# Fusing the first input-projection gate chunk into the norm-and-transpose stage, with the remaining chunks renumbered in the projection stage

A Trainium2 kernel in raw Bass, reviewed for correctness before it was run.

## The reference

~~~python
import jax, jax.numpy as jnp
from jax import lax
import numpy as np
D_MODEL = 1024
BATCH = 1
SEQ = 1024
DEPTH = 1
N_HEADS = 8
HEAD_DIM = 64
ATTN_WIDTH = N_HEADS * HEAD_DIM
DILATED_PATTERNS = ((128, 1), (512, 4), (2048, 16))
ATTN_BLOCK = 128
POOL_WINDOWS = (2, 4, 8, 16)
N_POOL_GROUPS = len(POOL_WINDOWS)
POOL_GROUP_DIM = 128
POOL_WIDTH = N_POOL_GROUPS * POOL_GROUP_DIM
N_BRANCHES = 2
IN_PROJ_WIDTH = 3 * ATTN_WIDTH + POOL_WIDTH + N_BRANCHES * D_MODEL
N_EXPERT_GROUPS = 4
EXPERTS_PER_GROUP = 8
N_EXPERTS = N_EXPERT_GROUPS * EXPERTS_PER_GROUP
TOP_K = 2
EXPERT_HIDDEN = 512
MOE_BLOCK = 128
RMS_EPS = 1e-6
NEG_INF = -1e30
kernel_name = "hybrid_dilated_attn_pool_hmoe"
def _rmsnorm(x, g):
    xf = x.astype(jnp.float32)
    y = xf * lax.rsqrt(jnp.mean(xf * xf, axis=-1, keepdims=True) + RMS_EPS)
    return (y * g.astype(jnp.float32)).astype(x.dtype)
def _dilated_branch(q, k, v, window, dilation):
    b_, h_, s_, e_ = q.shape
    steps = window // dilation
    span = dilation * ATTN_BLOCK
    s_pad = -(-s_ // span) * span
    n_strided = s_pad // dilation
    n_blk = n_strided // ATTN_BLOCK
    def to_blocks(t):
        t = jnp.pad(t, ((0, 0), (0, 0), (0, s_pad - s_), (0, 0)))
        t = t.reshape(b_, h_, n_strided, dilation, e_).transpose(0, 1, 3, 2, 4)
        return t.reshape(b_, h_, dilation, n_blk, ATTN_BLOCK, e_)
    def with_prev(t):
        prev = jnp.pad(t, ((0, 0), (0, 0), (0, 0), (1, 0), (0, 0), (0, 0)))[:, :, :, :-1]
        return jnp.concatenate([prev, t], axis=4)
    qb = to_blocks(q)
    kk = with_prev(to_blocks(k))
    vv = with_prev(to_blocks(v))
    s = jnp.einsum('bhcnqe,bhcnke->bhcnqk', qb, kk) * (HEAD_DIM ** -0.5)
    qi = jnp.arange(ATTN_BLOCK)[:, None]
    kj = jnp.arange(2 * ATTN_BLOCK)[None, :]
    dist = ATTN_BLOCK + qi - kj
    blk = jnp.arange(n_blk)[:, None, None]
    valid = (dist >= 0) & (dist <= steps) & (blk * ATTN_BLOCK - ATTN_BLOCK + kj >= 0)
    s = jnp.where(valid, s, NEG_INF)
    lse = jax.nn.logsumexp(s, axis=-1)
    p = jnp.exp(s - lse[..., None])
    o = jnp.einsum('bhcnqk,bhcnke->bhcnqe', p, vv)
    o = o.reshape(b_, h_, dilation, n_strided, e_).transpose(0, 1, 3, 2, 4).reshape(b_, h_, s_pad, e_)
    lse = lse.reshape(b_, h_, dilation, n_strided).transpose(0, 1, 3, 2).reshape(b_, h_, s_pad)
    return o[:, :, :s_], lse[:, :, :s_]
def _dilated_attention(q, k, v):
    outs, lses = [], []
    for window, dilation in DILATED_PATTERNS:
        o, l = _dilated_branch(q, k, v, window, dilation)
        outs.append(o)
        lses.append(l)
    wts = jax.nn.softmax(jnp.stack(lses, axis=0), axis=0)
    return jnp.einsum('gbhs,gbhse->bhse', wts, jnp.stack(outs, axis=0))
def _pool_mixer(u, w_mix, scale):
    b_, s_, _ = u.shape
    ug = u.reshape(b_, s_, N_POOL_GROUPS, POOL_GROUP_DIM).astype(jnp.float32)
    cs = jnp.cumsum(ug, axis=1)
    pos = jnp.arange(s_)
    outs = []
    for gi, w in enumerate(POOL_WINDOWS):
        c = cs[:, :, gi]
        lower = jnp.pad(c, ((0, 0), (w, 0), (0, 0)))[:, :s_]
        cnt = jnp.minimum(pos + 1, w).astype(jnp.float32)[None, :, None]
        outs.append((c - lower) / cnt - ug[:, :, gi])
    pooled = jnp.stack(outs, axis=2)
    mixed = jnp.einsum('bsgc,gcd->bsgd', pooled, w_mix.astype(jnp.float32))
    return (mixed.reshape(b_, s_, POOL_WIDTH) * scale.astype(jnp.float32)).astype(u.dtype)
def _hier_moe(h, w_rg, b_rg, w_re, b_re, w_gate, w_up, w_down):
    b_, s_, d_ = h.shape
    n_tok = b_ * s_
    hf = h.reshape(n_tok, d_)
    g_logits = jnp.dot(hf, w_rg).astype(jnp.float32) + b_rg.astype(jnp.float32)
    g_prob = jax.nn.softmax(g_logits, axis=-1)
    g_sel = jnp.argmax(g_logits, axis=-1).astype(jnp.int32)
    g_gate = jnp.take_along_axis(g_prob, g_sel[:, None], axis=1)[:, 0]
    e_logits_all = jnp.einsum('nd,gde->nge', hf, w_re).astype(jnp.float32) + b_re.astype(jnp.float32)
    e_logits = jnp.take_along_axis(e_logits_all, g_sel[:, None, None], axis=1)[:, 0]
    e_prob = jax.nn.softmax(e_logits, axis=-1)
    top_p, top_i = lax.top_k(e_prob, TOP_K)
    top_p = top_p / jnp.sum(top_p, axis=-1, keepdims=True)
    gate = g_gate[:, None] * top_p
    expert_id = g_sel[:, None] * EXPERTS_PER_GROUP + top_i.astype(jnp.int32)
    n_assign = n_tok * TOP_K
    e_flat = expert_id.reshape(n_assign)
    tok_flat = jnp.repeat(jnp.arange(n_tok, dtype=jnp.int32), TOP_K)
    w_flat = gate.reshape(n_assign)
    order = jnp.argsort(e_flat)
    e_s, tok_s, w_s = e_flat[order], tok_flat[order], w_flat[order]
    counts = jnp.bincount(e_flat, length=N_EXPERTS).astype(jnp.int32)
    start = jnp.cumsum(counts) - counts
    padded = (counts + MOE_BLOCK - 1) // MOE_BLOCK * MOE_BLOCK
    pend = jnp.cumsum(padded)
    pstart = pend - padded
    dest = pstart[e_s] + (jnp.arange(n_assign, dtype=jnp.int32) - start[e_s])
    buf_len = n_assign + N_EXPERTS * MOE_BLOCK
    n_blocks = buf_len // MOE_BLOCK
    buf_tok = jnp.full((buf_len,), n_tok, jnp.int32).at[dest].set(tok_s)
    buf_w = jnp.zeros((buf_len,), jnp.float32).at[dest].set(w_s)
    block_start = jnp.arange(n_blocks, dtype=jnp.int32) * MOE_BLOCK
    block_expert = jnp.minimum(jnp.searchsorted(pend, block_start, side='right'), N_EXPERTS - 1).astype(jnp.int32)
    x_rows = jnp.concatenate([hf, jnp.zeros((1, d_), hf.dtype)], axis=0)[buf_tok]
    x_rows = x_rows.reshape(n_blocks, MOE_BLOCK, d_)
    def expert_block(args):
        xb, e = args
        a = xb @ w_gate[e]
        bb = xb @ w_up[e]
        return (jax.nn.silu(a) * bb) @ w_down[e]
    y_rows = lax.map(expert_block, (x_rows, block_expert)).reshape(buf_len, d_)
    y = jnp.zeros((n_tok + 1, d_), jnp.float32).at[buf_tok].add(y_rows.astype(jnp.float32) * buf_w[:, None])
    return y[:n_tok].reshape(b_, s_, d_).astype(h.dtype)
def setup_inputs(seed: int = 0) -> dict:
    key = jax.random.key(seed)
    ks = jax.random.split(key, 18)
    f32 = jnp.float32
    nrm = lambda k, shape, scale: (jax.random.normal(k, shape, f32) * scale)
    return {
        "x": jax.random.normal(ks[0], (BATCH, SEQ, D_MODEL), f32),
        "norm1_g": 1.0 + nrm(ks[1], (DEPTH, D_MODEL), 0.02),
        "w_in": nrm(ks[2], (DEPTH, D_MODEL, IN_PROJ_WIDTH), D_MODEL ** -0.5),
        "q_norm_g": 1.0 + nrm(ks[3], (DEPTH, HEAD_DIM), 0.02),
        "k_norm_g": 1.0 + nrm(ks[4], (DEPTH, HEAD_DIM), 0.02),
        "w_attn_out": nrm(ks[5], (DEPTH, ATTN_WIDTH, D_MODEL), ATTN_WIDTH ** -0.5),
        "w_pool_mix": nrm(ks[6], (DEPTH, N_POOL_GROUPS, POOL_GROUP_DIM, POOL_GROUP_DIM), POOL_GROUP_DIM ** -0.5),
        "pool_scale": 1.0 + nrm(ks[7], (DEPTH, POOL_WIDTH), 0.1),
        "w_pool_out": nrm(ks[8], (DEPTH, POOL_WIDTH, D_MODEL), POOL_WIDTH ** -0.5),
        "w_o": nrm(ks[9], (DEPTH, D_MODEL, D_MODEL), D_MODEL ** -0.5),
        "norm2_g": 1.0 + nrm(ks[10], (DEPTH, D_MODEL), 0.02),
        "w_router_group": nrm(ks[11], (DEPTH, D_MODEL, N_EXPERT_GROUPS), D_MODEL ** -0.5),
        "b_router_group": nrm(ks[12], (DEPTH, N_EXPERT_GROUPS), 0.01),
        "w_router_expert": nrm(ks[13], (DEPTH, N_EXPERT_GROUPS, D_MODEL, EXPERTS_PER_GROUP), D_MODEL ** -0.5),
        "b_router_expert": nrm(ks[14], (DEPTH, N_EXPERT_GROUPS, EXPERTS_PER_GROUP), 0.01),
        "w_exp_gate": nrm(ks[15], (DEPTH, N_EXPERTS, D_MODEL, EXPERT_HIDDEN), D_MODEL ** -0.5),
        "w_exp_up": nrm(ks[16], (DEPTH, N_EXPERTS, D_MODEL, EXPERT_HIDDEN), D_MODEL ** -0.5),
        "w_exp_down": nrm(ks[17], (DEPTH, N_EXPERTS, EXPERT_HIDDEN, D_MODEL), EXPERT_HIDDEN ** -0.5),
    }
def reference(x, norm1_g, w_in, q_norm_g, k_norm_g, w_attn_out, w_pool_mix, pool_scale, w_pool_out,
              w_o, norm2_g, w_router_group, b_router_group, w_router_expert, b_router_expert,
              w_exp_gate, w_exp_up, w_exp_down):
    b_, s_, d_ = x.shape
    splits = [ATTN_WIDTH, 2 * ATTN_WIDTH, 3 * ATTN_WIDTH, 3 * ATTN_WIDTH + POOL_WIDTH,
              3 * ATTN_WIDTH + POOL_WIDTH + D_MODEL]
    for layer in range(DEPTH):
        h = _rmsnorm(x, norm1_g[layer])
        proj = h @ w_in[layer]
        q, k, v, u, gate_a, gate_p = jnp.split(proj, splits, axis=-1)
        q = _rmsnorm(q.reshape(b_, s_, N_HEADS, HEAD_DIM), q_norm_g[layer])
        k = _rmsnorm(k.reshape(b_, s_, N_HEADS, HEAD_DIM), k_norm_g[layer])
        v = v.reshape(b_, s_, N_HEADS, HEAD_DIM)
        q, k, v = (t.transpose(0, 2, 1, 3).astype(jnp.float32) for t in (q, k, v))
        attn = _dilated_attention(q, k, v).transpose(0, 2, 1, 3).reshape(b_, s_, ATTN_WIDTH).astype(x.dtype)
        y_a = attn @ w_attn_out[layer]
        y_p = _pool_mixer(u, w_pool_mix[layer], pool_scale[layer]) @ w_pool_out[layer]
        merged = jax.nn.sigmoid(gate_a) * y_a + jax.nn.sigmoid(gate_p) * y_p
        x = x + merged @ w_o[layer]
        h2 = _rmsnorm(x, norm2_g[layer])
        x = x + _hier_moe(h2, w_router_group[layer], b_router_group[layer], w_router_expert[layer],
                          b_router_expert[layer], w_exp_gate[layer], w_exp_up[layer], w_exp_down[layer])
    return x
_drawn_inputs = setup_inputs
def setup_inputs(seed=0):
    import zlib
    import numpy as np
    out = dict(_drawn_inputs(seed))
    spreads = {}
    factors = {'q_norm_g': 8.0, 'k_norm_g': 8.0, 'b_router_group': 7.117, 'b_router_expert': 3.977}
    for name, (base, spread) in spreads.items():
        noise = np.random.default_rng([zlib.crc32(name.encode()), seed]).standard_normal(out[name].shape)
        drawn = base * np.exp(spread * noise) if base else spread * noise
        out[name] = __import__('jax').numpy.asarray(drawn.astype(out[name].dtype))
    for name, factor in factors.items():
        out[name] = (out[name] * factor).astype(out[name].dtype)
    return out
~~~

## The kernel before

This version passed the check below.

Parts that the change does not touch are left out, as marked.

~~~python
from contextlib import ExitStack
import numpy as np
import concourse.bass as bass
from concourse import mybir
P = 128
ALU = mybir.AluOpType
ACT = mybir.ActivationFunctionType
AX_X = mybir.AxisListType.X
F32 = mybir.dt.float32
F32R = mybir.dt.float32r
I32 = mybir.dt.int32
U32 = mybir.dt.uint32
D = 1024
S = 1024
KC = D // P
TT = S // P
HD = 64
NH = 8
AW = NH * HD
PG = 4
WIN = (2, 4, 8, 16)
NW = 512
DILATED = ((128, 1), (512, 4), (2048, 16))
NG, NE = 4, 8
E = NG * NE
FH = 512
FC = FH // P
NR = NG + E
EPS = 1e-6
MASKED = -1e30
MOST = 16
NB = E + MOST
PAD = max(WIN)
C_ID, C_TRI, C_ONE = 0, P, 2 * P
C_CNT = 3 * P
C_D4 = C_CNT + PG * PAD
C_D8 = C_D4 + NG
C_EID = C_D8 + NE
C_TH = C_EID + E
C_TOK = C_TH + MOST
C_LOG = C_TOK + TT
C_IOTA = C_LOG + S
C_ALL = C_IOTA + P
# ... lines 44 to 66 left out
class Chain:
    def __init__(self, eng, sem, base=0):
        self.eng, self.sem, self.n = eng, sem, base
    def __call__(self, ins):
        self.n = self.n + 1
        ins.then_inc(self.sem, 1)
        self.eng.wait_ge(self.sem, self.n)
def three_passes(nc, out, a_hi, a_lo, b_hi, b_lo, first, last):
    nc.tensor.matmul(out, a_hi, b_hi, start=first, stop=False)
    nc.tensor.matmul(out, a_lo, b_hi, start=False, stop=False)
    return nc.tensor.matmul(out, a_hi, b_lo, start=False, stop=last)
class Scope:
    def __init__(self, nc, ctx, stage):
        self.nc, self.ctx, self.stage = nc, ctx, stage
    def sb(self, name, shape, dt=F32):
        return self.ctx.enter_context(self.nc.sbuf_tensor(f"{self.stage}_{name}", shape, dt))
    def ps(self, name, shape, dt=F32):
        return self.ctx.enter_context(self.nc.psum_tensor(f"{self.stage}_{name}_ps", shape, dt))
    def sem(self, name):
        return self.ctx.enter_context(self.nc.semaphore(f"{self.stage}_{name}"))
    def sems(self, name, n):
        return [self.sem(f"{name}{i}") for i in range(n)]
class SplitWeights:
    def __init__(self, nc, ctx, w_in):
        m = Scope(nc, ctx, "w_in")
        self.nc = nc
        self.QT, self.SL = 4, KC // 4
        self.raw = m.sb("raw", [P, 2, self.SL, NW])
        self.hi = m.sb("hi", [P, 2, KC, NW], F32R)
        self.lo = m.sb("lo", [P, 2, KC, NW], F32R)
        self.loaded = m.sems("loaded", 2)
        self.hi_done, self.lo_done = m.sem("hi_done"), m.sem("lo_done")
        self.rows = w_in[0].rearrange("(k p) n -> p k n", p=P)
    def load(self, sp, c, q, col):
        wait(sp, self.lo_done, c * self.QT + q - 1)
        sp.dma_start(self.raw[:, q % 2], self.rows[:, q * self.SL:(q + 1) * self.SL, bass.ds(col, NW)]
                     ).then_inc(self.loaded[q % 2], 16)
    def upper(self, act, c, q):
        act.wait_ge(self.loaded[q % 2], c * 32 + 16 * (q // 2 + 1))
        self.nc.scalar.copy(self.hi[:, c % 2, q * self.SL:(q + 1) * self.SL, :], self.raw[:, q % 2]
                            ).then_inc(self.hi_done, 1)
    def lower(self, eng, c, q):
        eng.wait_ge(self.hi_done, c * self.QT + q + 1)
        eng.tensor_tensor(self.lo[:, c % 2, q * self.SL:(q + 1) * self.SL, :], self.raw[:, q % 2],
                          self.hi[:, c % 2, q * self.SL:(q + 1) * self.SL, :].bitcast(F32),
                          ALU.subtract).then_inc(self.lo_done, 1)
def norm_and_transpose(nc, x, norm1_g, consts, w, h_hi, h_lo):
    with ExitStack() as ctx:
        m = Scope(nc, ctx, "norm")
        xs = m.sb("x", [P, TT, D])
        g = m.sb("g", [P, D])
        ident = m.sb("ident", [P, P])
        squares = m.sb("squares", [P, D])
        ssq = m.sb("ssq", [P, TT])
        var = m.sb("var", [P, TT])
        dev = m.sb("dev", [P, TT])
        rstd = m.sb("rstd", [P, TT])
        h = m.sb("h", [P, 2, D])
        turned = [m.ps(f"turned{b}", [P, KC, P]) for b in range(2)]
        x_loaded = m.sems("x_loaded", TT)
        g_loaded, id_loaded = m.sem("g_loaded"), m.sem("id_loaded")
        summed, var_done, dev_done = m.sem("summed"), m.sem("var_done"), m.sem("dev_done")
        rstd_done, scaled = m.sem("rstd_done"), m.sem("scaled")
        transposed, hi_done, lo_done = m.sem("transposed"), m.sem("hi_done"), m.sem("lo_done")
        half = TT // 2
        block = ctx.enter_context(nc.Block())
        @block.sync
        def _(sp):
            for t in range(TT):
                sp.dma_start(xs[:, t, :], x[0, t * P:(t + 1) * P, :]).then_inc(x_loaded[t], 16)
                if t == 0:
                    sp.dma_start(ident[:], consts[:, C_ID:C_ID + P]).then_inc(id_loaded, 16)
                    sp.dma_start(g[:], norm1_g[0:1, :].to_broadcast([P, D])).then_inc(g_loaded, 16)
            for q in range(w.QT):
                w.load(sp, 0, q, 3 * AW)
        @block.gpsimd
        def _(pool):
            for q in range(w.QT):
                w.lower(pool, 0, q)
        @block.scalar
        def _(act):
            def sums(b):
                for t in range(b * half, (b + 1) * half):
                    act.wait_ge(x_loaded[t], 16)
                    wait(act, summed, t)
                    nc.scalar.activation(squares[:], xs[:, t, :], ACT.Square,
                                         accum_out=ssq[:, t:t + 1]).then_inc(summed, 1)
            def root(b):
                act.wait_ge(var_done, b + 1)
                nc.scalar.activation(dev[:, b * half:(b + 1) * half], var[:, b * half:(b + 1) * half],
                                     ACT.Sqrt).then_inc(dev_done, 1)
            def upper(t):
                act.wait_ge(transposed, t + 1)
                nc.scalar.copy(h_hi[:, :, t * P:(t + 1) * P], turned[t % 2][:]).then_inc(hi_done, 1)
            sums(0)
            root(0)
            sums(1)
            root(1)
            for t in range(TT):
                upper(t)
                if t % 2:
                    w.upper(act, 0, t // 2)
        @block.vector
        def _(dve):
            def scale(b):
                r = slice(b * half, (b + 1) * half)
                dve.wait_ge(summed, (b + 1) * half)
                nc.vector.tensor_scalar(var[:, r], ssq[:, r], 1.0 / D, EPS, ALU.mult, ALU.add).then_inc(var_done, 1)
                dve.wait_ge(dev_done, b + 1)
                nc.vector.reciprocal(rstd[:, r], dev[:, r]).then_inc(rstd_done, 1)
                dve.wait_ge(rstd_done, b + 1)
            def apply(t):
                wait(dve, transposed, t - 1)
                nc.vector.scalar_tensor_tensor(out=h[:, t % 2, :], in0=xs[:, t, :], scalar=rstd[:, t:t + 1],
                                               in1=g[:], op0=ALU.mult, op1=ALU.mult).then_inc(scaled, 1)
            def lower(t):
                dve.wait_ge(hi_done, t + 1)
                nc.vector.tensor_tensor(h_lo[:, :, t * P:(t + 1) * P], turned[t % 2][:],
                                        h_hi[:, :, t * P:(t + 1) * P].bitcast(F32),
                                        ALU.subtract).then_inc(lo_done, 1)
            scale(0)
            dve.wait_ge(g_loaded, 16)
            for t in range(TT):
                apply(t)
                if t == 1:
                    scale(1)
                if t >= 1:
                    lower(t - 1)
            lower(TT - 1)
        @block.tensor
        def _(pe):
            pe.wait_ge(id_loaded, 16)
            for t in range(TT):
                pe.wait_ge(scaled, t + 1)
                wait(pe, lo_done, t - 1)
                for k in range(KC):
                    last = nc.tensor.transpose(turned[t % 2][:, k, :], h[:, t % 2, k * P:(k + 1) * P], ident[:])
                last.then_inc(transposed, 1)
def project(nc, w, h_hi, h_lo, qkv, rqk, u_dram, gates_dram):
    with ExitStack() as ctx:
        m = Scope(nc, ctx, "proj")
        CH = 8
        QT, SL, w_hi, w_lo = w.QT, w.SL, w.hi, w.lo
        staged = m.sb("staged", [P, 2, NW])
        sq = m.sb("sq", [P, 4 * AW])
        ssq = m.sb("ssq", [P, 2 * TT * NH])
        var = m.sb("var", [P, 2 * TT * NH])
        dev = m.sb("dev", [P, 2 * TT * NH])
        acc = [m.ps(f"acc{b}", [P, NW]) for b in range(4)]
        projected, evacuated = m.sem("projected"), m.sem("evacuated")
        stored = m.sems("stored", 2)
        var_done, dev_done, chain = m.sem("var_done"), m.sem("dev_done"), m.sem("chain")
        block = ctx.enter_context(nc.Block())
        @block.sync
        def _(sp):
            def load(c, col):
                for q in range(QT):
                    w.load(sp, c, q, col)
            with sp.Fori(1, 4) as c:
                load(c, c * NW - NW)
            with sp.Fori(4, CH) as c:
                load(c, c * NW)
        @block.scalar
        def _(act):
            def upper(c, q):
                if not isinstance(c, int) or c >= 2:
                    act.wait_ge(projected, c * 8 - 8)
                w.upper(act, c, q)
            def to_dram(c, t, dst, func, n):
                act.wait_ge(projected, c * 8 + t + 1)
                wait(act, stored[t % 2], n * 16)
                nc.scalar.activation(staged[:, t % 2, :], acc[t % 4][:], func).then_inc(evacuated, 1)
                act.wait_ge(evacuated, c * 8 + t + 1)
                act.dma_start(dst, staged[:, t % 2, :]).then_inc(stored[t % 2], 16)
            def split_next(c, t):
                if t % 2:
                    upper(c + 1, t // 2)
            def gate_chunk(c, more):
                for t in range(TT):
                    to_dram(c, t, gates_dram[t * P:(t + 1) * P, bass.ds(c * NW - 4 * NW, NW)],
                            ACT.Sigmoid, c * 4 - 12 + t // 2)
                    if more:
                        split_next(c, t)
            for t in range(TT):
                g, half = divmod(t, 2)
                to_dram(0, t, u_dram[g, :, half * NW:(half + 1) * NW], ACT.Copy, t // 2)
                if t % 2:
                    upper(1, t // 2)
            with act.Fori(1, 4) as c:
                for t in range(TT):
                    act.wait_ge(projected, c * 8 + t + 1)
                    nc.scalar.copy(qkv[:, c - 1, t, :], acc[t % 4][:]).then_inc(evacuated, 1)
                    split_next(c, t)
            with act.Fori(4, CH - 1) as c:
                gate_chunk(c, True)
            act.wait_ge(var_done, 1)
            nc.scalar.activation(dev[:], var[:], ACT.Sqrt).then_inc(dev_done, 1)
            gate_chunk(CH - 1, False)
            for b in range(2):
                act.wait_ge(stored[b], 16 * (4 + 16))
        @block.vector
        def _(dve):
            link = Chain(dve, chain)
            with dve.Fori(1, 5) as c:
                for q in range(QT):
                    w.lower(dve, c, q)
            dve.wait_ge(evacuated, 8 * 3)
            for s in range(2):
                for b in range(2):
                    half = qkv[:, s, b * 4:(b + 1) * 4, :].rearrange("p t n -> p (t n)")
                    link(nc.vector.tensor_tensor(sq[:], half, half, ALU.mult))
                    at = (s * 2 + b) * 4 * NH
                    link(nc.vector.tensor_reduce(ssq[:, at:at + 4 * NH], sq[:].rearrange("p (a e) -> p a e", e=HD),
                                                 AX_X, ALU.add))
            nc.vector.tensor_scalar(var[:], ssq[:], 1.0 / HD, EPS, ALU.mult, ALU.add).then_inc(var_done, 1)
            with dve.Fori(5, CH) as c:
                for q in range(QT):
                    w.lower(dve, c, q)
            dve.wait_ge(dev_done, 1)
            link(nc.vector.reciprocal(rqk[:].rearrange("p a b c -> p (a b c)"), dev[:]))
        @block.tensor
        def _(pe):
            def columns_first():
                for t in range(8):
                    g, half = divmod(t, 2)
                    wait(pe, evacuated, t - 3)
                    for k in range(KC):
                        if t == 0 and k % SL == 0:
                            pe.wait_ge(w.lo_done, k // SL + 1)
                        cols, toks = slice(g * P, (g + 1) * P), slice(half * NW, (half + 1) * NW)
                        last = three_passes(nc, acc[t % 4][:], w_hi[:, 0, k, cols], w_lo[:, 0, k, cols],
                                            h_hi[:, k, toks], h_lo[:, k, toks], k == 0, k == KC - 1)
                    last.then_inc(projected, 1)
            def tokens_first(c):
                for t in range(TT):
                    pe.wait_ge(evacuated, c * 8 + t - 3)
                    toks = slice(t * P, (t + 1) * P)
                    for k in range(KC):
                        if t == 0 and k % SL == 0:
                            pe.wait_ge(w.lo_done, c * QT + k // SL + 1)
                        last = three_passes(nc, acc[t % 4][:], h_hi[:, k, toks], h_lo[:, k, toks],
                                            w_hi[:, c % 2, k, :], w_lo[:, c % 2, k, :], k == 0, k == KC - 1)
                    last.then_inc(projected, 1)
            columns_first()
            with pe.Fori(1, CH) as c:
                tokens_first(c)
def attend(nc, consts, quarters, q_norm_g, k_norm_g, u_dram, qkv, rqk, attn_hi, attn_lo, pooled):
    with ExitStack() as ctx:
        m = Scope(nc, ctx, "attn")
        PAIRS, IT = NH // 2, 2 * TT
        ORDER = (0, 6, 1, 5, 2, 4, 3, 7)
        TURNS = {IT: [(0, 0)], IT + 1: [(0, 1), (1, 0)], IT + 2: [(1, 1)]}
        ident = m.sb("ident", [P, P])
        log_held = m.sb("log_held", [P, S])
        ratio = m.sb("ratio", [P, PG, PAD])
        norm_g = m.sb("norm_g", [P, 2])
        scale_g = m.sb("scale_g", [P, 2])
        qk_st = m.sb("qk_st", [P, 2, TT, 2, 2, HD])
        v_st = m.sb("v_st", [P, TT, P])
        q_split = m.sb("q_split", [P, 2, S], F32R)
# ... lines 327 to 336 left out
        run = m.sb("run", [P, 2, PAD + S])
        score = [m.ps(f"score{b}", [P, S]) for b in range(2)]
        turned = m.ps("turned", [P, TT, P])
        out = [m.ps(f"out{b}", [P, 2, NW // 2]) for b in range(2)]
        c_loaded, g_loaded, u_loaded = m.sem("c_loaded"), m.sem("g_loaded"), m.sem("u_loaded")
        g_scaled, qk_staged, v_staged = m.sem("g_scaled"), m.sem("qk_staged"), m.sem("v_staged")
# ... lines 343 to 345 left out
        rden_done, normed, out_turned = m.sem("rden_done"), m.sem("normed"), m.sem("out_turned")
        summed, hi_done, lo_done = m.sem("summed"), m.sem("hi_done"), m.sem("lo_done")
        padded, pool_chain, windows_done = m.sem("padded"), m.sem("pool_chain"), m.sem("windows_done")
        averaged = m.sem("averaged")
        block = ctx.enter_context(nc.Block())
        @block.sync
        def _(sp):
            sp.dma_start(ident[:], consts[:, C_ID:C_ID + P]).then_inc(c_loaded, 16)
            sp.dma_start(log_held[:], consts[:, C_LOG:C_LOG + S]).then_inc(c_loaded, 16)
            sp.dma_start(ratio[:].rearrange("p g w -> p (g w)"), consts[:, C_CNT:C_CNT + PG * PAD]
                         ).then_inc(c_loaded, 16)
            for i, g in enumerate((q_norm_g, k_norm_g)):
# ... lines 358 to 361 left out
            for q in (0, 1):
                quarters.load(sp, q)
        @block.gpsimd
        def _(pool):
# ... lines 366 to 385 left out
        def _(dve):
# ... lines 387 to 397 left out
            def qk_lower(hp, a, s):
                low = slice(HD, P) if s == 0 else slice(0, P)
                hi, lo = (q_split, q_split) if s == 0 else (k_hi, k_lo)
                for half in range(2):
                    cols = slice(half * NW, (half + 1) * NW)
                    dve.wait_ge(qk_hi_done, hp * 8 + a * 4 + s * 2 + half + 1)
                    nc.vector.scalar_tensor_tensor(
                        out=lo[low, a, cols], in0=score[s][low, cols], scalar=scale_g[low, s:s + 1],
                        in1=hi[low, a, cols].bitcast(F32), op0=ALU.mult, op1=ALU.subtract).then_inc(qk_lo_done, 1)
            def mask_and_max(hp, i):
                b, n = i % 2, (ORDER[i // 2] + 1) * P
# ... lines 409 to 419 left out
            def normalise(hp, t):
# ... lines 421 to 423 left out
                nc.vector.tensor_tensor(
                    heads_out[:, t % 2, :].rearrange("p (a e) -> p a e", a=2),
                    out[t % 2][:, 0, 0:P].rearrange("p (a e) -> p a e", a=2),
                    rden[:, t % 2].unsqueeze(2).to_broadcast([P, 2, HD]), ALU.mult).then_inc(normed, 1)
            def lower(hp, t):
                dve.wait_ge(hi_done, hp * TT + t + 1)
                at = (slice(None), hp, slice(ORDER[t] * P, (ORDER[t] + 1) * P))
                nc.vector.tensor_tensor(attn_lo[at], out[t % 2][:, 1, 0:P], attn_hi[at].bitcast(F32),
                                        ALU.subtract).then_inc(lo_done, 1)
            def average(g):
                dve.wait_ge(windows_done, g + 1)
# ... lines 435 to 468 left out
        def _(act):
# ... lines 470 to 481 left out
            def copy_prob(hp, i):
# ... lines 483 to 485 left out
                nc.scalar.copy(prob_t[:, b, 0:j, :], turned[:, 0:j, :]).then_inc(p_copied, 1)
            def upper(hp, t):
                act.wait_ge(out_turned, hp * TT + t + 1)
                nc.scalar.copy(attn_hi[:, hp, ORDER[t] * P:(ORDER[t] + 1) * P], out[t % 2][:, 1, 0:P]
# ... lines 490 to 511 left out
        def _(pe):
# ... lines 513 to 543 left out
            def weigh(hp, i):
# ... lines 545 to 547 left out
                if a == 0:
                    wait(pe, lo_done, hp * TT + max(t - 1, 0))
                if i == 0:
                    pe.wait_ge(v_staged, hp + 1)
# ... lines 552 to 580 left out
class Quarters:
    SL = 2
    def __init__(self, nc, ctx, w_attn_out, w_pool_out, w_o):
        m = Scope(nc, ctx, "quarters")
        self.nc = nc
        self.raw = ctx.enter_context(nc.sbuf_tensor("quarters_raw", [P, 2, self.SL, NW], F32, side="right"))
# ... lines 587 to 591 left out
        self.sources += [o[c, q] for c in range(2) for q in range(4)]
    def load(self, sp, n):
        wait(sp, self.lo_done, n - 1)
        sp.dma_start(self.raw[:, n % 2], self.sources[n]).then_inc(self.loaded[n % 2], 16)
    def upper(self, act, n, w_hi):
        act.wait_ge(self.loaded[n % 2], 16 * (n // 2 + 1))
        self.nc.scalar.copy(w_hi, self.raw[:, n % 2]).then_inc(self.hi_done, 1)
    def lower(self, dve, n, w_hi, w_lo):
        dve.wait_ge(self.hi_done, n + 1)
        self.nc.vector.tensor_tensor(w_lo, self.raw[:, n % 2], w_hi.bitcast(F32), ALU.subtract
                                     ).then_inc(self.lo_done, 1)
def merge(nc, consts, quarters, gates_dram, w_pool_mix, pool_scale, attn_hi, attn_lo, pooled,
          pool_hi, pool_lo, mt_hi, mt_lo):
    with ExitStack() as ctx:
        m = Scope(nc, ctx, "merge")
        QT, SL, BK = 4, 2, AW // P
# ... lines 608 to 625 left out
        def _(sp):
            sp.dma_start(mix[:], w_pool_mix[0].rearrange("g c d -> c g d")).then_inc(mix_loaded, 16)
            def gates(n):
                c, t = divmod(n, TT)
                wait(sp, added, n - 1)
# ... lines 631 to 634 left out
            for g in range(PG):
                sp.dma_start(pscale[:, g:g + 1], pool_scale[0, g * P:(g + 1) * P].unsqueeze(1)).then_inc(mix_loaded, 16)
            sp.dma_start(ident[:], consts[:, C_ID:C_ID + P]).then_inc(id_loaded, 16)
            for q in (2, 3):
                quarters.load(sp, q)
# ... lines 640 to 650 left out
        def _(act):
# ... lines 652 to 655 left out
            def mix_upper(n):
                g, half = divmod(n, 2)
                act.wait_ge(mixed, n + 1)
                nc.scalar.activation(pool_hi[:, g, half * NW:(half + 1) * NW], mixed_ps[n % 4][:], ACT.Copy,
                                     scale=pscale[:, g:g + 1]).then_inc(mix_hi, 1)
            def upper(n):
                c, t = divmod(n, TT)
                act.wait_ge(transposed, n + 1)
# ... lines 664 to 677 left out
        def _(dve):
# ... lines 679 to 687 left out
            def combine(n):
                b = n % 2
                dve.wait_ge(gate_loaded[b], 32 * (n // 2 + 1))
                dve.wait_ge(attn_done, n + 1)
                nc.vector.tensor_tensor(part[:, 0, :], acc[b][0][:], gate[:, b, 0, :], ALU.mult).then_inc(gated, 1)
                dve.wait_ge(pool_done, n + 1)
                nc.vector.tensor_tensor(part[:, 1, :], acc[b][1][:], gate[:, b, 1, :], ALU.mult).then_inc(gated, 1)
                dve.wait_ge(gated, 2 * n + 2)
                wait(dve, transposed, n - 1)
                nc.vector.tensor_tensor(merged[:, b, :], part[:, 0, :], part[:, 1, :], ALU.add).then_inc(added, 1)
                dve.wait_ge(added, n + 1)
            def lower(n):
                c, t = divmod(n, TT)
                dve.wait_ge(hi_done, n + 1)
                at = (slice(None), slice(c * BK, (c + 1) * BK), slice(t * P, (t + 1) * P))
                nc.vector.tensor_tensor(mt_lo[at], turned[n % 2][:], mt_hi[at].bitcast(F32),
                                        ALU.subtract).then_inc(lo_done, 1)
            for c in range(2):
                for q in range(QT):
# ... lines 707 to 717 left out
        def _(pe):
            def branch(n, s, hi, lo, done):
                c, t = divmod(n, TT)
                toks = slice(t * P, (t + 1) * P)
                for k in range(BK):
                    q = (s * BK + k) // SL
                    if t == 0 and k % SL == 0:
                        pe.wait_ge(quarters.lo_done, c * QT + q + 1)
                    last = three_passes(nc, acc[n % 2][s][:], hi[:, k, toks], lo[:, k, toks],
                                        w_hi[:, s * BK + k, :], w_lo[:, s * BK + k, :], k == 0, k == BK - 1)
                last.then_inc(done, 1)
                return last
            def turn(n):
                pe.wait_ge(added, n + 1)
                wait(pe, lo_done, n - 1)
                for j in range(BK):
                    last = nc.tensor.transpose(turned[n % 2][:, j, :], merged[:, n % 2, j * P:(j + 1) * P], ident[:])
# ... lines 735 to 753 left out
def output_and_norm(nc, consts, quarters, x, norm2_g, w_rg, w_re, mt_hi, mt_lo, logits_t, x1_dram, h2_dram):
    with ExitStack() as ctx:
        m = Scope(nc, ctx, "out")
        QT, SL = 4, KC // 4
# ... lines 758 to 774 left out
        FIRST = 2 * QT
# ... lines 776 to 781 left out
        def _(sp):
# ... lines 783 to 789 left out
            for n in range(2 * TT):
# ... lines 791 to 794 left out
                if n == 0:
                    sp.dma_start(ident[:], consts[:, C_ID:C_ID + P]).then_inc(c_loaded, 16)
                    sp.dma_start(g[:], norm2_g[0:1, :].to_broadcast([P, D])).then_inc(c_loaded, 16)
                    sp.dma_start(router[:, :, 0:NG], w_rg[0].rearrange("(p c) e -> p c e", c=KC)).then_inc(r_loaded, 16)
# ... lines 799 to 839 left out
        def _(dve):
# ... lines 841 to 843 left out
            def add(n):
                c, t = divmod(n, TT)
                dve.wait_ge(x_loaded[n % 2], 16 * (n // 2 + 1))
                dve.wait_ge(projected, n + 1)
                nc.vector.tensor_tensor(x1[:, t, c * NW:(c + 1) * NW], acc[n % 4][:], xin[:, n % 2, :],
                                        ALU.add).then_inc(added, 1)
# ... lines 850 to 873 left out
        def _(pe):
            def products(n):
                c, t = divmod(n, TT)
                toks = slice(t * P, (t + 1) * P)
                wait(pe, added, n - 3)
                for k in range(KC):
                    if t == 0 and k % SL == 0:
                        pe.wait_ge(quarters.lo_done, FIRST + c * QT + k // SL + 1)
                    last = three_passes(nc, acc[n % 4][:], mt_hi[:, k, toks], mt_lo[:, k, toks],
                                        w_hi[:, c, k, :], w_lo[:, c, k, :], k == 0, k == KC - 1)
                last.then_inc(projected, 1)
            def turn(t):
                pe.wait_ge(normed, t + 1)
# ... lines 887 to 908 left out
class ExpertBlocks:
    HALF = D * FH // P // 2
# ... lines 911 to 940 left out
    def counts_of_blocks(self):
        return [*self.w_hi_done, *self.w_lo_done, *self.used, self.row_ready, self.y_row_ready, self.x_turned, self.x_hi_done,
                self.x_lo_done, self.act_done, self.hid_done, self.h_turned, self.h_hi_done, self.h_lo_done,
                self.y_copied]
    def load(self, sp, i, expert, mats):
        for h in [2 * w + j for w in mats for j in range(2)]:
            src = self.w[h // 2][0, expert].rearrange("(p c) n -> p (c n)", p=P)
# ... lines 948 to 961 left out
    def store_y(self, pool, i, b, n, column):
        if n is not None:
            wait(pool, self.stored[b], n * 16)
        self.nc.gpsimd.tensor_copy(self.y_row_of[b][:], self.y_idx[:, bass.ds(column, 1)]).then_inc(self.y_row_ready, 1)
        rows_due, copies_due = held_value(pool, i + 1), held_value(pool, i + 1)
# ... lines 967 to 969 left out
        pool.indirect_dma_start(out=self.y_dram,
                                out_offset=bass.IndirectOffsetOnAxis(ap=self.y_row_of[b][:, 0:1], axis=0),
                                in_=self.y[:, b, :], in_offset=None, bounds_check=2 * S - 1, oob_is_err=False
                                ).then_inc(self.stored[b], 16)
    def turn_x(self, pe, i, b, n):
        pe.wait_ge(self.gathered[b], n * 16 + 16)
# ... lines 976 to 987 left out
    def w_upper(self, act, i, h):
        act.wait_ge(self.loaded[h], (i - self.first) * 16 + 16)
        wait(act, self.used[h], i)
        self.nc.scalar.copy(self.w_hi[:, h, :], self.raw[:, h, :]).then_inc(self.w_hi_done[h], 1)
    def w_lower(self, eng, i, h):
        eng.wait_ge(self.w_hi_done[h], i + 1)
# ... lines 994 to 1047 left out
    def copy_y(self, act, i, b, n):
        act.wait_ge(self.used[5], i + 1)
        if n is not None:
            wait(act, self.stored[b], n * 16)
        self.nc.scalar.copy(self.y[:, b, :], self.y_ps[:].rearrange("p c n -> p (c n)")).then_inc(self.y_copied, 1)
def x1_into_raw(sp, x, blocks_done, x1_dram, raw, loaded):
# ... lines 1054 to 1058 left out
def psum_of_experts(m):
    return (m.ps("xt", [P, KC, P]), m.ps("gate", [P, FH]), m.ps("up", [P, FH]), m.ps("ht", [P, FC, P]),
            m.ps("y", [P, D // NW, NW]))
def route_and_experts(nc, soft, consts, b_rg, b_re, w_gate, w_up, w_down, logits_t, row_idx, y_idx, gates, over,
                      raw, h2_dram, x1_dram, y_dram):
    with ExitStack() as ctx:
# ... lines 1065 to 1112 left out
        def _(sp):
            sp.dma_start(ident[:], consts[:, C_ID:C_ID + P]).then_inc(c_loaded, 16)
            sp.dma_start(tri[:], consts[:, C_TRI:C_TRI + P]).then_inc(c_loaded, 16)
            sp.dma_start(ones[:], consts[:, C_ONE:C_ONE + P]).then_inc(c_loaded, 16)
            sp.dma_start(small[:], consts[:, C_D4:C_LOG]).then_inc(c_loaded, 16)
            sp.dma_start(iota[:], consts[:, C_IOTA:C_ALL]).then_inc(c_loaded, 16)
            sp.dma_start(bias[:, 0:NG], b_rg[0:1, :].to_broadcast([P, NG])).then_inc(b_loaded, 16)
            sp.dma_start(bias[:, NG:NR], b_re.rearrange("a g e -> a (g e)").to_broadcast([P, E])).then_inc(b_loaded, 16)
# ... lines 1121 to 1131 left out
        def _(pool):
# ... lines 1133 to 1151 left out
            for b in range(2):
                pool.wait_ge(x.stored[b], 16 * E // 2)
        @block.scalar
        def _(act):
# ... lines 1156 to 1320 left out
        def _(pe):
# ... lines 1322 to 1358 left out
            x.down(pe, E - 1)
def blocks_beyond(nc, soft, consts, w_gate, w_up, w_down, row_idx, y_idx, over, raw, h2_dram, x1_dram, y_dram):
    with ExitStack() as ctx:
        m = Scope(nc, ctx, "beyond")
# ... lines 1363 to 1381 left out
        def _(sp):
            sp.dma_start(ident[:], consts[:, C_ID:C_ID + P]).then_inc(id_loaded, 16)
            def body(i):
                expert = sp.value_load(over[0:1, bass.ds(i, 1)], min_val=0, max_val=E - 1)
# ... lines 1386 to 1388 left out
        def _(pool):
            x.clear_rows(pool)
            def body(i):
                x.gather(pool, i, 0, i + E - 1)
                x.store_y(pool, i, 0, None, i + E - 1)
                pool.wait_ge(x.stored[0], i * 16)
            each(pool, body)
        @block.scalar
# ... lines 1397 to 1429 left out
def clear_released_semaphores(nc):
# ... lines 1431 to 1433 left out
    with nc.Block() as block:
        @block.gpsimd
        def _(pool):
            for a, b in zip(first, last):
                pool.sem_clear(range(a, b + 1))
def combine(nc, gates, raw, y_dram, out):
    with ExitStack() as ctx:
        m = Scope(nc, ctx, "sum")
        x1 = raw[:, 0:4, :].rearrange("p h (t d) -> p (h t) d", d=D)
        y = m.sb("y", [P, TT, 2, D])
        y_loaded = m.sems("y_loaded", TT)
        first, added, stored = m.sem("first"), m.sem("added"), m.sem("stored")
        block = ctx.enter_context(nc.Block())
        @block.sync
# ... lines 1448 to 1452 left out
        def _(dve):
            for t in range(TT):
                dve.wait_ge(y_loaded[t], 16)
                for k, done in ((0, first), (1, added)):
                    nc.vector.scalar_tensor_tensor(out=x1[:, t, :], in0=y[:, t, k, :], scalar=gates[:, k, t:t + 1],
                                                   in1=x1[:, t, :], op0=ALU.mult, op1=ALU.add).then_inc(done, 1)
                    if k == 0:
                        dve.wait_ge(first, t + 1)
        @block.scalar
        def _(act):
            for t in range(TT):
                act.wait_ge(added, t + 1)
                act.dma_start(out[0, t * P:(t + 1) * P, :], x1[:, t, :]).then_inc(stored, 16)
            act.wait_ge(stored, 16 * TT)
def decoder_layer(nc, x, norm1_g, w_in, q_norm_g, k_norm_g, w_attn_out, w_pool_mix, pool_scale, w_pool_out, w_o,
                  norm2_g, w_rg, b_rg, w_re, b_re, w_gate, w_up, w_down, consts, out):
    def dram(name, shape, dt=F32):
        return nc.dram_tensor(name, shape, dt).ap()
    u_dram = dram("u_scratch", [PG, P, S])
    gates_dram = dram("gates_scratch", [S, 2 * D])
    x1_dram = dram("x1_scratch", [S, D])
    h2_dram = dram("h2_scratch", [S, D])
    y_dram = dram("y_scratch", [2 * S, D])
    def held(ctx, side, *tensors):
        return [ctx.enter_context(nc.sbuf_tensor(n, s, d, side=side)) for n, s, d in tensors]
    heads, merged, branches, qkv_held, quarters_held = (ExitStack() for _ in range(5))
    with ExitStack() as small:
        soft = Scope(nc, small, "soft")
        h_hi, h_lo = held(heads, "left", ("h_hi", [P, KC, S], F32R), ("h_lo", [P, KC, S], F32R))
        w = SplitWeights(nc, heads, w_in)
        norm_and_transpose(nc, x, norm1_g, consts, w, h_hi, h_lo)
        quarters = Quarters(nc, quarters_held, w_attn_out, w_pool_out, w_o)
        qkv, rqk = held(qkv_held, "right", ("qkv", [P, 3, TT, AW], F32), ("rqk", [P, 2, TT, NH], F32))
        project(nc, w, h_hi, h_lo, qkv, rqk, u_dram, gates_dram)
        heads.close()
        attn_hi, attn_lo, pooled = held(branches, "left", ("attn_hi", [P, AW // P, S], F32R),
                                        ("attn_lo", [P, AW // P, S], F32R), ("pooled", [P, PG, S], F32))
        attend(nc, consts, quarters, q_norm_g, k_norm_g, u_dram, qkv, rqk, attn_hi, attn_lo, pooled)
        qkv_held.close()
        pool_hi, pool_lo = held(branches, "left", *((n, [P, PG, S], F32R) for n in ("pool_hi", "pool_lo")))
        mt_hi, mt_lo = held(merged, "right", ("mt_hi", [P, KC, S], F32R), ("mt_lo", [P, KC, S], F32R))
        merge(nc, consts, quarters, gates_dram, w_pool_mix, pool_scale, attn_hi, attn_lo, pooled,
              pool_hi, pool_lo, mt_hi, mt_lo)
        branches.close()
        logits_t, row_idx, y_idx, gates, over = held(
            small, "left", ("logits_t", [P, S], F32), ("row_idx", [P, NB], U32), ("y_idx", [P, NB], U32),
            ("gates", [P, 2, TT], F32), ("over", [P, 1 + MOST], I32))
        output_and_norm(nc, consts, quarters, x, norm2_g, w_rg, w_re, mt_hi, mt_lo, logits_t, x1_dram, h2_dram)
        merged.close()
        quarters_held.close()
        (raw,) = held(small, "left", ("raw", [P, 6, ExpertBlocks.HALF], F32))
        route_and_experts(nc, soft, consts, b_rg, b_re, w_gate, w_up, w_down, logits_t, row_idx, y_idx, gates,
                          over, raw, h2_dram, x1_dram, y_dram)
        clear_released_semaphores(nc)
        blocks_beyond(nc, soft, consts, w_gate, w_up, w_down, row_idx, y_idx, over, raw, h2_dram, x1_dram, y_dram)
        combine(nc, gates, raw, y_dram, out)
_INS = ["x", "norm1_g", "w_in", "q_norm_g", "k_norm_g", "w_attn_out", "w_pool_mix", "pool_scale", "w_pool_out", "w_o",
        "norm2_g", "w_router_group", "b_router_group", "w_router_expert", "b_router_expert", "w_exp_gate",
        "w_exp_up", "w_exp_down"]
_OUTS = [((1, S, D), "float32")]
def kernel(**inputs):
# ... lines 1514 to 1519 left out
    for name, a in [(n, _np.ascontiguousarray(inputs[n])) for n in _INS] + [("shape_constants", shape_constants())]:
        arrays[f"in_{name}_dram"] = a
        args.append(nc.dram_tensor(f"in_{name}_dram", a.shape, _mybir.dt.from_np(a.dtype), kind="ExternalInput").ap())
    for i, (shape, dtype) in enumerate(_OUTS):
        dt = _mybir.dt.from_np(_np.dtype(dtype))
        args.append(nc.dram_tensor(f"out_{i}_dram", shape, dt, kind="ExternalOutput").ap())
# ... lines 1526 to 1529 left out
~~~

## The change

The change starts the input projection inside the norm stage: as each 128-token tile is normalised, transposed and split into upper and lower parts, the tensor engine multiplies it by the last gate chunk of `w_in`, so it no longer idles between transposes. The scalar engine splits one weight quarter per token tile and applies the sigmoid to finished products. GpSimd computes the lower halves of two weight chunks, so the pool-input chunk is ready when `project` begins. `project` then handles seven chunks instead of eight, with every weight index shifted by one.

~~~diff
--- before.py
+++ after.py
@@ -109,9 +109,9 @@
         eng.wait_ge(self.hi_done, c * self.QT + q + 1)
         eng.tensor_tensor(self.lo[:, c % 2, q * self.SL:(q + 1) * self.SL, :], self.raw[:, q % 2],
                           self.hi[:, c % 2, q * self.SL:(q + 1) * self.SL, :].bitcast(F32),
                           ALU.subtract).then_inc(self.lo_done, 1)
-def norm_and_transpose(nc, x, norm1_g, consts, w, h_hi, h_lo):
+def norm_and_first_chunk(nc, x, norm1_g, consts, w, h_hi, h_lo, gates_dram):
     with ExitStack() as ctx:
         m = Scope(nc, ctx, "norm")
         xs = m.sb("x", [P, TT, D])
         g = m.sb("g", [P, D])
@@ -122,8 +122,11 @@
         dev = m.sb("dev", [P, TT])
         rstd = m.sb("rstd", [P, TT])
         h = m.sb("h", [P, 2, D])
         turned = [m.ps(f"turned{b}", [P, KC, P]) for b in range(2)]
+        acc = [m.ps(f"acc{b}", [P, NW]) for b in range(4)]
+        staged = m.sb("staged", [P, 2, NW])
+        projected, evacuated, stored = m.sem("projected"), m.sem("evacuated"), m.sems("stored", 2)
         x_loaded = m.sems("x_loaded", TT)
         g_loaded, id_loaded = m.sem("g_loaded"), m.sem("id_loaded")
         summed, var_done, dev_done = m.sem("summed"), m.sem("var_done"), m.sem("dev_done")
         rstd_done, scaled = m.sem("rstd_done"), m.sem("scaled")
@@ -136,14 +139,20 @@
                 sp.dma_start(xs[:, t, :], x[0, t * P:(t + 1) * P, :]).then_inc(x_loaded[t], 16)
                 if t == 0:
                     sp.dma_start(ident[:], consts[:, C_ID:C_ID + P]).then_inc(id_loaded, 16)
                     sp.dma_start(g[:], norm1_g[0:1, :].to_broadcast([P, D])).then_inc(g_loaded, 16)
+                if t == half:
+                    for q in range(2):
+                        w.load(sp, 0, q, 4 * AW + 3 * NW)
+            for q in range(2, w.QT):
+                w.load(sp, 0, q, 4 * AW + 3 * NW)
             for q in range(w.QT):
-                w.load(sp, 0, q, 3 * AW)
+                w.load(sp, 1, q, 3 * AW)
         @block.gpsimd
         def _(pool):
-            for q in range(w.QT):
-                w.lower(pool, 0, q)
+            for c in range(2):
+                for q in range(w.QT):
+                    w.lower(pool, c, q)
         @block.scalar
         def _(act):
             def sums(b):
                 for t in range(b * half, (b + 1) * half):
@@ -161,12 +170,24 @@
             sums(0)
             root(0)
             sums(1)
             root(1)
+            def gates(t):
+                act.wait_ge(projected, t + 1)
+                wait(act, stored[t % 2], 16 * (t // 2))
+                nc.scalar.activation(staged[:, t % 2, :], acc[t % 4][:], ACT.Sigmoid).then_inc(evacuated, 1)
+                act.wait_ge(evacuated, t + 1)
+                act.dma_start(gates_dram[t * P:(t + 1) * P, 3 * NW:4 * NW], staged[:, t % 2, :]
+                              ).then_inc(stored[t % 2], 16)
             for t in range(TT):
                 upper(t)
-                if t % 2:
-                    w.upper(act, 0, t // 2)
+                w.upper(act, t // w.QT, t % w.QT)
+                if t >= 2:
+                    gates(t - 2)
+            gates(TT - 2)
+            gates(TT - 1)
+            for b in range(2):
+                act.wait_ge(stored[b], 16 * TT // 2)
         @block.vector
         def _(dve):
             def scale(b):
                 r = slice(b * half, (b + 1) * half)
@@ -194,19 +215,32 @@
                     lower(t - 1)
             lower(TT - 1)
         @block.tensor
         def _(pe):
+            def products(t):
+                pe.wait_ge(lo_done, t + 1)
+                wait(pe, evacuated, t - 3)
+                toks = slice(t * P, (t + 1) * P)
+                for k in range(KC):
+                    if t == 0 and k % w.SL == 0:
+                        pe.wait_ge(w.lo_done, k // w.SL + 1)
+                    last = three_passes(nc, acc[t % 4][:], h_hi[:, k, toks], h_lo[:, k, toks],
+                                        w.hi[:, 0, k, :], w.lo[:, 0, k, :], k == 0, k == KC - 1)
+                last.then_inc(projected, 1)
             pe.wait_ge(id_loaded, 16)
             for t in range(TT):
                 pe.wait_ge(scaled, t + 1)
                 wait(pe, lo_done, t - 1)
                 for k in range(KC):
                     last = nc.tensor.transpose(turned[t % 2][:, k, :], h[:, t % 2, k * P:(k + 1) * P], ident[:])
                 last.then_inc(transposed, 1)
+                if t >= 1:
+                    products(t - 1)
+            products(TT - 1)
 def project(nc, w, h_hi, h_lo, qkv, rqk, u_dram, gates_dram):
     with ExitStack() as ctx:
         m = Scope(nc, ctx, "proj")
-        CH = 8
+        CH = 7
         QT, SL, w_hi, w_lo = w.QT, w.SL, w.hi, w.lo
         staged = m.sb("staged", [P, 2, NW])
         sq = m.sb("sq", [P, 4 * AW])
         ssq = m.sb("ssq", [P, 2 * TT * NH])
@@ -220,9 +254,9 @@
         @block.sync
         def _(sp):
             def load(c, col):
                 for q in range(QT):
-                    w.load(sp, c, q, col)
+                    w.load(sp, c + 1, q, col)
             with sp.Fori(1, 4) as c:
                 load(c, c * NW - NW)
             with sp.Fori(4, CH) as c:
                 load(c, c * NW)
@@ -230,9 +264,9 @@
         def _(act):
             def upper(c, q):
                 if not isinstance(c, int) or c >= 2:
                     act.wait_ge(projected, c * 8 - 8)
-                w.upper(act, c, q)
+                w.upper(act, c + 1, q)
             def to_dram(c, t, dst, func, n):
                 act.wait_ge(projected, c * 8 + t + 1)
                 wait(act, stored[t % 2], n * 16)
                 nc.scalar.activation(staged[:, t % 2, :], acc[t % 4][:], func).then_inc(evacuated, 1)
@@ -262,15 +296,15 @@
             act.wait_ge(var_done, 1)
             nc.scalar.activation(dev[:], var[:], ACT.Sqrt).then_inc(dev_done, 1)
             gate_chunk(CH - 1, False)
             for b in range(2):
-                act.wait_ge(stored[b], 16 * (4 + 16))
+                act.wait_ge(stored[b], 16 * TT // 2 * (CH - 3))
         @block.vector
         def _(dve):
             link = Chain(dve, chain)
             with dve.Fori(1, 5) as c:
                 for q in range(QT):
-                    w.lower(dve, c, q)
+                    w.lower(dve, c + 1, q)
             dve.wait_ge(evacuated, 8 * 3)
             for s in range(2):
                 for b in range(2):
                     half = qkv[:, s, b * 4:(b + 1) * 4, :].rearrange("p t n -> p (t n)")
@@ -280,9 +314,9 @@
                                                  AX_X, ALU.add))
             nc.vector.tensor_scalar(var[:], ssq[:], 1.0 / HD, EPS, ALU.mult, ALU.add).then_inc(var_done, 1)
             with dve.Fori(5, CH) as c:
                 for q in range(QT):
-                    w.lower(dve, c, q)
+                    w.lower(dve, c + 1, q)
             dve.wait_ge(dev_done, 1)
             link(nc.vector.reciprocal(rqk[:].rearrange("p a b c -> p (a b c)"), dev[:]))
         @block.tensor
         def _(pe):
@@ -291,22 +325,22 @@
                     g, half = divmod(t, 2)
                     wait(pe, evacuated, t - 3)
                     for k in range(KC):
                         if t == 0 and k % SL == 0:
-                            pe.wait_ge(w.lo_done, k // SL + 1)
+                            pe.wait_ge(w.lo_done, QT + k // SL + 1)
                         cols, toks = slice(g * P, (g + 1) * P), slice(half * NW, (half + 1) * NW)
-                        last = three_passes(nc, acc[t % 4][:], w_hi[:, 0, k, cols], w_lo[:, 0, k, cols],
+                        last = three_passes(nc, acc[t % 4][:], w_hi[:, 1, k, cols], w_lo[:, 1, k, cols],
                                             h_hi[:, k, toks], h_lo[:, k, toks], k == 0, k == KC - 1)
                     last.then_inc(projected, 1)
             def tokens_first(c):
                 for t in range(TT):
                     pe.wait_ge(evacuated, c * 8 + t - 3)
                     toks = slice(t * P, (t + 1) * P)
                     for k in range(KC):
                         if t == 0 and k % SL == 0:
-                            pe.wait_ge(w.lo_done, c * QT + k // SL + 1)
+                            pe.wait_ge(w.lo_done, c * QT + QT + k // SL + 1)
                         last = three_passes(nc, acc[t % 4][:], h_hi[:, k, toks], h_lo[:, k, toks],
-                                            w_hi[:, c % 2, k, :], w_lo[:, c % 2, k, :], k == 0, k == KC - 1)
+                                            w_hi[:, (c + 1) % 2, k, :], w_lo[:, (c + 1) % 2, k, :], k == 0, k == KC - 1)
                     last.then_inc(projected, 1)
             columns_first()
             with pe.Fori(1, CH) as c:
                 tokens_first(c)
@@ -1479,9 +1513,9 @@
     with ExitStack() as small:
         soft = Scope(nc, small, "soft")
         h_hi, h_lo = held(heads, "left", ("h_hi", [P, KC, S], F32R), ("h_lo", [P, KC, S], F32R))
         w = SplitWeights(nc, heads, w_in)
-        norm_and_transpose(nc, x, norm1_g, consts, w, h_hi, h_lo)
+        norm_and_first_chunk(nc, x, norm1_g, consts, w, h_hi, h_lo, gates_dram)
         quarters = Quarters(nc, quarters_held, w_attn_out, w_pool_out, w_o)
         qkv, rqk = held(qkv_held, "right", ("qkv", [P, 3, TT, AW], F32), ("rqk", [P, 2, TT, NH], F32))
         project(nc, w, h_hi, h_lo, qkv, rqk, u_dram, gates_dram)
         heads.close()
~~~

## The check

The check is the build for the chip, then a run in the instruction-level simulator with its race detector on. The run must end, and the outputs must be finite and agree with the reference within bounds. The ways it can end:

A. it passes
B. a data race: two accesses to the same memory (SBUF, PSUM or DRAM) that nothing orders, a PSUM bank conflict among them
C. a semaphore race: a wait that different increments can meet, or an increment or clear that is not ordered with a wait and can change what the wait sees
D. deadlock or hang: instructions wait on each other for ever, whether the build finds the cycle, the simulator stops, or the run times out
E. NaN or inf turns up in an output or on the way
F. wrong values: finite, but they differ from the reference by more than the check allows
G. a read of memory that was never written or still holds another tile's data, or an access out of bounds
H. the build refuses the kernel: no space, an operand or instruction that the hardware rules do not allow, or a check of the builder such as low-precision accumulation
I. the chip stops the program with an error

## The review, before the run

**Order of work inside the norm block (least trusted).** Three engines now form a loop through `transposed`, `w.hi_done` and `w.lo_done`.

Tensor engine, in program order:
- t=0 transposes tile 0, so `transposed`=1.
- t=1 transposes tile 1, so `transposed`=2, and then runs `products(0)`.
- Tile 2 is transposed only after `products(0)` has been issued in full.

`products(0)` runs all eight k with `if t == 0 and k % w.SL == 0: pe.wait_ge(w.lo_done, k // w.SL + 1)`. With `w.SL`=2 it needs `w.lo_done` at 1, 2, 3 and 4 for k=0, 2, 4 and 6. All four quarters of weight chunk 0 must be lowered before the engine can go on.

Scalar engine, in program order after `root(1)`: `upper(t)` then `w.upper(act, t // w.QT, t % w.QT)`.
- t=0: `upper(0)` needs `transposed`≥1, which holds. Quarter 0 is split and GpSimd lowers it, so `w.lo_done`=1.
- t=1: `upper(1)` needs `transposed`≥2, which holds. Quarter 1 is split, so `w.lo_done`=2.
- t=2: `upper(2)` begins with `act.wait_ge(transposed, t + 1)`, that is ≥3. Quarter 2 is split only after it.

At k=4 the tensor engine waits for `w.lo_done`≥3. GpSimd's third `w.lower` waits for `hi_done`≥3, which only the scalar engine's `w.upper` for quarter 2 supplies. That call sits behind `transposed`≥3, which only the tensor engine's tile-2 transposes supply, and those sit behind `products(0)`. The cycle is closed.

No other engine increments these semaphores. The Trainium skill's architecture page says engines meet only through semaphores, and its TensorE page says matmuls start and complete in program order, so nothing can slip past the wait. The old version was safe because its norm block contained no matmul that waited on weights.

**Other waits in that block.** `scale(1)` after `apply(1)` needs `summed`≥8 and `dev_done`≥2. Both come from the scalar engine before its tile loop, so they are safe. `products` also waits for the vector engine's `lo_done`≥t+1, which is reachable for t=0.

**Weight buffers.** `raw` slot reuse is guarded by `wait(sp, self.lo_done, c * self.QT + q - 1)`. Chunks 0 and 1 fill `hi`/`lo` slots 0 and 1 for the first time, so no reader is overrun. `loaded[q % 2]` has one DMA in flight at a time.

**`acc` and `staged`.** Four `acc` banks are recycled under `wait(pe, evacuated, t - 3)`. `staged` is reused under `stored[t % 2]` at 16*(t//2). The closing wait of `16 * TT // 2` = 64 matches four stores per slot.

**Space.** PSUM holds two `turned` tensors of two banks and four `acc` banks, exactly eight. SBUF in this block is about 136 KiB held plus 53 KiB local, about 189 KiB. `project` already used about 206 KiB.

**Renumbering in `project`.** Chunk c uses weight chunk c+1.
- Slot `(c + 1) % 2` agrees with `w.upper(act, c + 1, q)`.
- The wait `c * QT + QT + k // SL + 1` matches the total of quarters lowered.
- `upper(1, q)` overwrites slot 0, whose reader ended with the previous block. Later ones wait for `projected`≥c*8-8, the end of chunk c-2.
- Lowering covers 1..4 and 5..6.
- The final store wait is 16*8//2*4 = 256, which is 4 `u` stores plus 12 gate stores per slot.

**Columns.** The early chunk loads 4*AW+3*NW = 3584 and writes gate columns 1536 to 2048. The remaining gate chunks start at 2048, 2560 and 3072. Coverage is complete with no overlap.

**Numerics.** The same three-pass product is used with the same operand roles as the other gate chunks. Nothing there looks doubtful.

**Semaphores.** Four more are allocated in the norm scope. The allocator's handling of released ones is not shown, so a small doubt remains.

Chances: A 2, B 1, C 1, D 94, E 0, F 1, G 0, H 1, I 0.
Forecast: D

## The result

The version deadlocked.

~~~text
DeadlockException: Deadlock detected!
simulate(): machine quiescent with 49 timeline(s) still parked — deadlock:
  core 0 I-132: parked on SemWait { wait: SyncWait { sync_type: semaphore, id: 123, ant_name: Some("norm_transposed"), wait_mode: sem_ge_imm, wait_value: Some(3), wait_reg: None }, receive_overhead_ns: 8 }
  core 0 I-134: parked on DeviceAcquire { device: Engine { engine: Activation, component: WAIT_STAGE }, role: OTHER, parts: DeviceParts { mask: 65535, mode: 0 } }
  core 0 I-136: parked on DeviceAcquire { device: Engine { engine: Activation, component: WAIT_STAGE }, role: OTHER, parts: DeviceParts { mask: 65535, mode: 0 } }
  core 0 I-138: parked on DeviceAcquire { device: Engine { engine: Activation, component: WAIT_STAGE }, role: OTHER, parts: DeviceParts { mask: 65535, mode: 0 } }
  core 0 I-219: parked on SemWait { wait: SyncWait { sync_type: semaphore, id: 124, ant_name: Some("norm_hi_done"), wait_mode: sem_ge_imm, wait_value: Some(3), wait_reg: None }, receive_overhead_ns: 7 }
  core 0 I-221: parked on DeviceAcquire { device: Engine { engine: DVE, component: WAIT_STAGE }, role: OTHER, parts: DeviceParts { mask: 65535, mode: 0 } }
  core 0 I-223: parked on DeviceAcquire { device: Engine { engine: DVE, component: WAIT_STAGE }, role: OTHER, parts: DeviceParts { mask: 65535, mode: 0 } }
  core 0 I-225: parked on DeviceAcquire { device: Engine { engine: DVE, component: WAIT_STAGE }, role: OTHER, parts: DeviceParts { mask: 65535, mode: 0 } }
  core 0 I-227: parked on DeviceAcquire { device: Engine { engine: DVE, component: WAIT_STAGE }, role: OTHER, parts: DeviceParts { mask: 65535, mode: 0 } }
  core 0 I-229: parked on DeviceAcquire { device: Engine { engine: DVE, component: WAIT_STAGE }, role: OTHER, parts: DeviceParts { mask: 65535, mode: 0 } }
  core 0 I-231: parked on DeviceAcquire { device: Engine { engine: DVE, component: WAIT_STAGE }, role: OTHER, parts: DeviceParts { mask: 65535, mode: 0 } }
  core 0 I-233: parked on DeviceAcquire { device: Engine { engine: DVE, component: WAIT_STAGE }, role: OTHER, parts: DeviceParts { mask: 65535, mode: 0 } }
  core 0 I-235: parked on DeviceAcquire { device: Engine { engine: DVE, component: WAIT_STAGE }, role: OTHER, parts: DeviceParts { mask: 65535, mode: 0 } }
  core 0 I-275: parked on DeviceAcquire { device: Engine { engine: PE, component: WAIT_STAGE }, role: OTHER, parts: DeviceParts { mask: 65535, mode: 0 } }
[cut]
~~~

## The repair

A later version passed the same check. Against the failing version:

~~~diff
--- before.py
+++ after.py
@@ -174,19 +174,20 @@
             def gates(t):
                 act.wait_ge(projected, t + 1)
                 wait(act, stored[t % 2], 16 * (t // 2))
                 nc.scalar.activation(staged[:, t % 2, :], acc[t % 4][:], ACT.Sigmoid).then_inc(evacuated, 1)
                 act.wait_ge(evacuated, t + 1)
                 act.dma_start(gates_dram[t * P:(t + 1) * P, 3 * NW:4 * NW], staged[:, t % 2, :]
                               ).then_inc(stored[t % 2], 16)
             for t in range(TT):
                 upper(t)
-                w.upper(act, t // w.QT, t % w.QT)
+                for c, q in [(0, 2 * t), (0, 2 * t + 1)] if t < 2 else [(1, t - 2)] if t < 6 else []:
+                    w.upper(act, c, q)
                 if t >= 2:
                     gates(t - 2)
             gates(TT - 2)
             gates(TT - 1)
             for b in range(2):
                 act.wait_ge(stored[b], 16 * TT // 2)
         @block.vector
         def _(dve):
             def scale(b):
~~~

## Why

The fault is the pacing of the weight split in the scalar engine's loop, set against the new matmuls in the tensor engine's loop of the same block. Neither loop is wrong alone.

**Tensor engine.** The new lines are `if t >= 1:` and `products(t - 1)`.
- Trips t=0 and t=1 transpose tiles 0 and 1, bringing `transposed` to 2. Trip t=1 then issues `products(0)`.
- The transposes of tile 2 come later, in trip t=2.
- Inside `products(0)`, `pe.wait_ge(w.lo_done, k // w.SL + 1)` runs at k=0, 2, 4 and 6 with `w.SL` = 2. It asks for 1, 2, 3 and 4, so all four quarters of weight chunk 0 are needed.

**Scalar engine.** The lines are `upper(t)` and then `w.upper(act, t // w.QT, t % w.QT)`.
- Trips t=0 and t=1 split quarters 0 and 1, so `w.hi_done` reaches 2. GpSimd lowers them, so `w.lo_done` reaches 2.
- Trip t=2 begins with `upper(2)`, whose `act.wait_ge(transposed, t + 1)` asks for 3. The split of quarter 2 comes after that wait.

The circle is then closed:
- The scalar engine waits for `transposed` ≥ 3, which only the tile 2 transposes give.
- Those stand behind `products(0)` on the tensor engine. At k=4 that call waits for `w.lo_done` ≥ 3.
- GpSimd's third `w.lower` waits for `w.hi_done` ≥ 3.
- That increment stands behind `upper(2)` on the scalar engine.

The tool shows the first link: I-132, parked on `norm_transposed` with `wait_value: Some(3)`. Its line names no engine; by the code it is the scalar engine's wait in `upper(2)`. The vector engine's wait on `norm_hi_done` for 3 is `lower(2)`, a victim of the stalled `upper(2)`. It is the norm stage's own `hi_done`, not the weights' `w.hi_done`. The entries parked on `WAIT_STAGE` are queued instructions of Activation, DVE and PE that cannot yet enter their engine's wait stage.

The version before could not lock here. It also spread the quarters over the tile loop (`if t % 2:`), but its norm block held no matmul that waited on weights.

**The repair.** One line is replaced, and nothing in the repair is unrelated. Trip t=0 now splits quarters 0 and 1, and trip t=1 splits quarters 2 and 3. All four splits therefore precede `upper(2)`.
- The reload of raw slots does not block this. `wait(sp, self.lo_done, c * self.QT + q - 1)` asks for 1 before quarter 2 and 2 before quarter 3. GpSimd supplies both from quarters already split.
- `w.lo_done` reaches 4 with `transposed` at 2, `products(0)` completes, and tile 2 is transposed.
- Chunk 1 follows in trips 2 to 5. The eight calls keep their order, so every count in `project` stays the same.

This removes the cycle rather than hiding it, and the later version passed.

A half measure would not do. Calling `w.upper` before `upper` at one quarter per trip puts quarter 2 in time. Quarter 3 would still stand behind `upper(2)` while `products(0)` waits for 4 at k=6 (not run).

The printed part of the message does not show the tensor engine's or GpSimd's own semaphore wait; it is cut after a PE `WAIT_STAGE` entry. Their wait values come from the code.

## On a chip

It would hang on a chip as well, since the cycle lies in the semaphore waits of the code and does not depend on timing. The Trainium skill's hang-debugging page lists an unsatisfiable set of semaphore waits as a cause of hangs. Its TensorE page limits reordering to pulling weight loads ahead, with matmuls in program order, so the tile 2 transposes cannot overtake `products(0)`.

## The review in hindsight

The review was right, in both letter and cause. The deciding step was to write each engine's calls in program order and compare them at one trip: "Quarter 2 is split only after it", set beside the finding that all four quarters must be lowered before the tensor engine goes on. It predicted the scalar engine's wait as `transposed` ≥ 3, which is the value the tool printed.

It also explained why the version before was safe: its norm block had no matmul waiting on weights. That kept the shared pacing of splits from looking harmless by precedent.

One thing could have been added. The vector engine stops as well, at `lower(2)`, because `hi_done` stays at 2; the tool lists that wait too. It is a consequence and changes nothing in the verdict.

## What to carry to other kernels

When a consumer moves into a loop that also paces its producer, write out each engine's calls in program order and find the first trip at which the consumer needs the whole operand. Everything that first use needs must be produced before the producing engine reaches a wait that only the consumer's next trip can meet. Here the first product needed four weight quarters, while one quarter per trip gave only two before the scalar engine waited for the third tile's transposes. In a deadlock listing, separate the waits that form the cycle from those behind it, and match semaphores by their full printed name.
